# A change to a kernel

A Trainium2 kernel in raw Bass. Each change is traced through the code before it is run; then its result is given, and at the end why.

## The inputs

From the reference program:

~~~python
D_MODEL = 1024
BATCH = 1
SEQ = 1024
DEPTH = 1
DEC_BATCH = 8
DEC_SEQ = 16
PAST_LEN = 512
CHUNK = 64
N_META = 16
CONV_WIDTH = 3
CONV_DIM = D_MODEL
SB_HEADS = 8
SB_HEAD_DIM = D_MODEL // SB_HEADS
SB_DIM = SB_HEADS * SB_HEAD_DIM
Q_BLOCK = 128
EPS = 1e-6
SPLITS = (CONV_DIM, CONV_DIM, CONV_DIM, CONV_DIM, SB_DIM, SB_DIM, SB_DIM, SB_DIM, D_MODEL, D_MODEL)
IN_DIM = sum(SPLITS)
SPLIT_OFFSETS = [int(o) for o in np.cumsum(SPLITS)[:-1]]
kernel_name = "gated_conv_stickbreak_hybrid_step"
_drawn_inputs = setup_inputs
def setup_inputs(seed: int = 0) -> dict:
    key = jax.random.key(seed)
    ks = jax.random.split(key, 16)
    nrm = jax.random.normal
    f32 = jnp.float32
    return {
        "x_prompt": nrm(ks[0], (BATCH, SEQ, D_MODEL), f32),
        "x_sample": nrm(ks[1], (DEC_BATCH, DEC_SEQ, D_MODEL), f32),
        "cache_k": nrm(ks[2], (DEPTH, DEC_BATCH, PAST_LEN, SB_HEADS, SB_HEAD_DIM), f32),
        "cache_v": nrm(ks[3], (DEPTH, DEC_BATCH, PAST_LEN, SB_HEADS, SB_HEAD_DIM), f32),
        "state_conv": nrm(ks[4], (DEPTH, DEC_BATCH, CONV_WIDTH - 1, CONV_DIM), f32),
        "meta_tokens": nrm(ks[5], (N_META, D_MODEL), f32),
        "norm_g": 1.0 + 0.01 * nrm(ks[6], (DEPTH, D_MODEL), f32),
        "w_in": nrm(ks[7], (DEPTH, D_MODEL, IN_DIM), f32) * D_MODEL ** -0.5,
        "b_in": 0.01 * nrm(ks[8], (DEPTH, IN_DIM), f32),
        "q_norm_g": 1.0 + 0.01 * nrm(ks[9], (DEPTH, SB_HEAD_DIM), f32),
        "k_norm_g": 1.0 + 0.01 * nrm(ks[10], (DEPTH, SB_HEAD_DIM), f32),
        "conv_w": nrm(ks[11], (DEPTH, CONV_WIDTH, CONV_DIM), f32) * CONV_WIDTH ** -0.5,
        "w_conv_o": nrm(ks[12], (DEPTH, CONV_DIM, D_MODEL), f32) * CONV_DIM ** -0.5,
        "w_sb_o": nrm(ks[13], (DEPTH, SB_DIM, D_MODEL), f32) * SB_DIM ** -0.5,
        "w_o": nrm(ks[14], (DEPTH, D_MODEL, D_MODEL), f32) * D_MODEL ** -0.5,
    }
def setup_inputs(seed=0):
    import zlib
    import numpy as np
    out = dict(_drawn_inputs(seed))
    spreads = {}
    factors = {'norm_g': 3.89,
     'b_in': 4.118,
     'q_norm_g': 64.0,
     'k_norm_g': 24.748,
     'cache_k': 8.0,
     'cache_v': 8.0,
     'state_conv': 3.353}
    for name, (base, spread) in spreads.items():
        noise = np.random.default_rng([zlib.crc32(name.encode()), seed]).standard_normal(out[name].shape)
        drawn = base * np.exp(spread * noise) if base else spread * noise
        out[name] = __import__('jax').numpy.asarray(drawn.astype(out[name].dtype))
    for name, factor in factors.items():
        out[name] = (out[name] * factor).astype(out[name].dtype)
    return out
~~~

## The kernel

This version passes the check below. Parts that the changes do not touch are left out, as marked.

~~~python
from collections import namedtuple
from contextlib import ExitStack
import concourse.bass as bass
from concourse import mybir
F32 = mybir.dt.float32
F32R = mybir.dt.float32r
BF16 = mybir.dt.bfloat16
ALU = mybir.AluOpType
ACT = mybir.ActivationFunctionType
P = 128
D = 1024
KC = D // P
META, SEQ, NB, DS, PAST = 16, 1024, 8, 16, 512
HEADS, HD = 8, 128
PT = SEQ // P
SAMPLE0 = META + SEQ
TOK = SAMPLE0 + NB * DS
LIVE = TOK - META
TILES = PT + 2
# ... lines 20 to 33 left out
def split_product(pe, out, left, right, ks=range(KC)):
    (lh, ll), (rh, rl) = left, right
    for k in ks:
        pe.matmul(out, lh(k), rh(k), start=k == 0, stop=False)
        pe.matmul(out, lh(k), rl(k), start=False, stop=False)
        mm = pe.matmul(out, ll(k), rh(k), start=False, stop=k == KC - 1)
    return mm
class Group:
    pass
Programs = namedtuple("Programs", "sync gpsimd tensor scalar vector")
class Core:
    def __init__(self, nc, ctx):
        self.nc, self.ctx = nc, ctx
    def sem(self, name):
        return self.ctx.enter_context(self.nc.semaphore(name))
    def sb(self, ctx, name, shape, dt=F32):
        return ctx.enter_context(self.nc.sbuf_tensor(name, shape, dt))
HELD = {}
def hold(eng, sem, value):
    eng.wait_ge(sem, value)
    eng.sem_inc(HELD["waits_held"], 1)
class WeightTiles:
    def __init__(self, c, ctx, name, slots, per_round, after=None, rounds=0):
# ... lines 57 to 71 left out
    def start_pool(self, pool):
        pool.sem_inc(self.lo_ok, self.slots)
    def load(self, sp, i, j, src):
        s = j % self.slots
        sp.wait_ge(self.lo_ok, self.count(i, j) + 1)
        sp.dma_start(self.raw[:, s, :, :], src).then_inc(self.raw_in[s], 16)
# ... lines 78 to 82 left out
    def split_lo(self, pool, i, j):
        s = j % self.slots
        pool.wait_ge(self.hi_ok, self.count(i, j) + 1)
        pool.tensor_tensor(self.lo[:, s, :, :], self.raw[:, s, :, :], self.hi[:, s, :, :].bitcast(F32),
                           ALU.subtract).then_inc(self.lo_ok, 1)
    def ready(self, pe, i, j):
        pe.wait_ge(self.lo_ok, self.count(i, j) + 1 + self.slots)
    def product(self, pe, j, out, right, ks=range(KC)):
        s = j % self.slots
        return split_product(pe, out, (lambda k: self.hi[:, s, k, :], lambda k: self.lo[:, s, k, :]), right, ks)
def x_moving(c, c0, c1):
    return (lambda k: c.xh[:, k, c0:c1], lambda k: c.xl[:, k, c0:c1])
NORM_ORDER = [META_TILE] + list(range(PT + 1))
CHUNK_TILES = [4, 7, 10]
def front(c, d):
# ... lines 98 to 100 left out
    with ExitStack() as ctx:
# ... lines 102 to 105 left out
        last = c.sb(ctx, "last_u", [P, KC, 2 + NB * 2])
# ... lines 107 to 145 left out
    yh_ok = c.sem("yh_ok")
    yl_ok = c.sem("yl_ok")
# ... lines 148 to 171 left out
    def sync(sp, load_qkv, first_loads):
# ... lines 173 to 198 left out
        def two_blocks(i, more):
            for b in range(2):
# ... lines 201 to 204 left out
                if b and not more:
                    sp.wait_ge(yl_ok, 3 * KC)
# ... lines 207 to 265 left out
    def tensor(pe):
        def turn(p):
            n = rows[p]
            pe.wait_ge(normed, p + 1)
            for j in range(2):
                if p:
                    pe.wait_ge(lo_ok, 2 * (p - 1) + j + 1)
                for k in range(4):
                    mm = pe.transpose(c.bank_t[j][:, k * P:k * P + n],
                                      xn[0:n, p % 3, (4 * j + k) * P:(4 * j + k + 1) * P], c.ident[0:n, 0:n])
                mm.then_inc(turned, 1)
        def conv_chunk(i, j, n):
# ... lines 278 to 285 left out
            w.product(pe, j, banks[q % 2][:, 0:c1 - c0], x_moving(c, c0, c1)).then_inc(full, 1)
        pe.wait_ge(made, 3)
        for p in range(TILES):
            turn(p)
            if p == 4:
# ... lines 291 to 294 left out
                for k in range(KC):
                    mm = pe.transpose(c.bank_o[:, 128 + 16 * k:144 + 16 * k], st16[:, k * P:(k + 1) * P],
                                      c.ident[0:16, 0:16])
                mm.then_inc(small_turned, 1)
# ... lines 299 to 314 left out
        for k in range(KC):
            mm = pe.transpose(c.bank_z[0:18, k * P:(k + 1) * P], last[:, k, :], c.ident[:, :])
        mm.then_inc(last_turned, 1)
        def two_blocks(i, first):
            for j in range(6):
                b = 2 * i + j // 3
                wg.ready(pe, i, j)
                for n, (c0, c1) in enumerate(CHL):
# ... lines 323 to 326 left out
                    elif j % 3 == 1:
                        if first and j == 1 and n == 0:
                            pe.wait_ge(yl_ok, 3 * KC)
# ... lines 330 to 334 left out
                    wg.product(pe, j, g_banks[n][:, 0:c1 - c0], right).then_inc(g_full, 1)
# ... lines 336 to 338 left out
    def scalar(act, first_splits):
# ... lines 340 to 363 left out
        def one_conv(i, more):
            def rest_of_y(n):
                c0, c1 = CHL[n]
                hold(act, y_ok, 3 * i + n + 1)
                act.activation(row(yh, i, c0 - META, c1 - META),
                               yt[:, c0 - META:c1 - META], ACT.Copy).then_inc(yh_ok, 1)
# ... lines 370 to 420 left out
        act.wait_ge(yl_ok, 3 * KC)
# ... lines 422 to 424 left out
    def vector(dve):
# ... lines 426 to 433 left out
        def lo(p):
            n, (c0, c1) = rows[p], tile_cols(NORM_ORDER[p])
            for j in range(2):
                dve.wait_ge(hi_ok, 2 * p + j + 1)
                dve.tensor_tensor(c.xl[:, 4 * j:4 * j + 4, c0:c1],
                                  c.bank_t[j][:, :].rearrange("p (k n) -> p k n", k=4)[:, :, 0:n],
                                  c.xh[:, 4 * j:4 * j + 4, c0:c1].bitcast(F32), ALU.subtract).then_inc(lo_ok, 1)
# ... lines 441 to 456 left out
        with dve.Fori(0, KC) as i:
            dve.tensor_copy(us[:, :, 0:2], state[:, bass.ds(i, 1), :].rearrange("p o (b j) -> p (o b) j", j=2)
                            ).then_inc(u_ok, 1)
            for n, (c0, c1) in enumerate(CH):
# ... lines 461 to 464 left out
                mm = dve.scalar_tensor_tensor(out=up[:, c0:e], in0=banks[q % 2][:, 0:e - c0], scalar=bias("h", i),
                                              in1=cs[:, c0:e], op0=ALU.add, op1=ALU.mult)
                if n < 2:
                    mm.then_inc(d_out, 1)
            mm.then_inc(u_ok, 1)
# ... lines 470 to 476 left out
            for r in range(3):
# ... lines 478 to 482 left out
                for dst, src in pairs:
                    if r == 0:
                        dve.tensor_scalar(dst, src, wr, None, ALU.mult).then_inc(tap_ok, 1)
# ... lines 486 to 499 left out
            for n, (c0, c1) in enumerate(CHL):
# ... lines 501 to 507 left out
                dve.wait_ge(yh_ok, 3 * i + n + 1)
                dve.tensor_tensor(row(yl, i, a, b), yt[:, a:b],
                                  row(yh, i, a, b).bitcast(F32), ALU.subtract).then_inc(yl_ok, 1)
        dve.wait_ge(last_turned, 1)
        dve.tensor_copy(last_rows[:, 0:512], c.bank_z[0:18, 0:512]).then_inc(last_out, 1)
        dve.tensor_copy(last_rows[:, 512:1024], c.bank_z[0:18, 512:1024]).then_inc(last_out, 1)
        with dve.Fori(0, KC) as i:
            dve.wait_ge(m_stored, 16 * i + 16)
            for n, (c0, c1) in enumerate(CHL):
                dve.wait_ge(g_full, 9 * i + 3 + n + 1)
                dve.wait_ge(g_ok, 3 * i + n + 1)
                dve.tensor_tensor(outs[:, 0, c0 - META:c1 - META], g_banks[n][:, 0:c1 - c0],
                                  gate[:, c0 - META:c1 - META], ALU.mult).then_inc(m_ok, 1)
    def y_c_used(eng):
        eng.wait_ge(g_full, 9 * (KC - 1) + 6)
    def bank_read(eng, n):
        eng.wait_ge(s_ok, 3 * (KC - 1) + n + 1 + 3)
    def all_stored(eng):
        eng.wait_ge(stored, 32)
        eng.wait_ge(m_stored, 16 * (KC + 1))
        eng.wait_ge(s_stored, 16 * (KC + 1))
    done = Group()
    done.y_c_used, done.bank_read, done.stored = y_c_used, bank_read, all_stored
    return Programs(sync, gpsimd, tensor, scalar, vector), done
ORDER = [7, 6, 5, 4, "samples", 3, 2, 1, 0]
UNITS = len(ORDER)
# ... lines 534 to 542 stand in the diff
    items = ["meta"] + list(range(ORDER[u] + 1))
    return [items[i:i + 4] for i in range(0, len(items), 4)]
def prompt_units_before(u):
    return u - (u > SAMPLE_UNIT)
def groups_before(u):
# ... lines 548 to 554 stand in the diff
    elif slot < UNITS + 1:
        groups = [("a", slot - 1, g) for g in range(len(value_groups(slot - 1)))]
        before += groups[:2]
        if slot <= 3:
            after += [("k", 2 * slot)] + groups[2:] + [("k", 2 * slot + 1)]
        if slot > SAMPLE_UNIT and slot < UNITS:
            after += [("v", 2 * (slot - SAMPLE_UNIT - 1)), ("v", 2 * (slot - SAMPLE_UNIT - 1) + 1)]
        if slot >= 2 and nxt:
            after.append(("x", slot - 2))
        if slot == UNITS and nxt:
            after += [("x", TILES - 2), ("x", TILES - 1)]
    return before, after
def turn_plan(nxt):
# ... lines 568 to 574 stand in the diff
    cache_v = d["cache_v"][0].rearrange("b (n p) h d -> b p n h d", p=P)
    plans = {True: turn_plan(True), False: turn_plan(False)}
    wz, w3, w3h, w3l, bias3, gain, qk, v = buf.wz, buf.w3, buf.w3h, buf.w3l, buf.bias3, buf.gain, buf.qk, buf.v
    qkn, junk, ss, ms, rs, half = buf.qkn, buf.junk, buf.ss, buf.ms, buf.rs, buf.half
    beta, keep, at, ats, kc, vc, kt = buf.beta, buf.keep, buf.at, buf.ats, buf.kc, buf.vc, buf.kt
    qbd, ot, zs = buf.qbd, buf.ot, buf.zs
    y_again = w3[:, :, :].rearrange("p k e -> p (k e)")
# ... lines 582 to 584 left out
    proj_ok, proj_out = c.sem("proj_bank_full"), c.sem("proj_bank_out")
# ... lines 586 to 590 left out
    score_ok, kq_ok = c.sem("scores_ok"), c.sem("cache_scores_ok")
    keep_ok, beta_ok = c.sem("keep_ok"), c.sem("beta_ok")
# ... lines 593 to 596 left out
    qbd_ok = c.sem("q_block_ok")
    zsig_ok = c.sem("z_sig_ok")
# ... lines 599 to 604 stand in the diff
        n = plan[key]
        return FIRST_T + NT * h + n, c.bank_t[n % 2]
    def proj_bank(h, par, n):
        return FIRST_P + NPROJ * h + n, c.bank_p[(FIRST_P + par + n) % 2]
    def z_bank(h, par, n):
        if n:
            return proj_bank(h, par, n - 1)
        return FIRST_P + NPROJ * h - 1, c.bank_p[(FIRST_P + par - 1) % 2]
    def head_block(name, h):
        return bass.ds(h + OFF[name] // P, 1)
    def all_heads(eng, head):
# ... lines 616 to 628 left out
    def load_z(sp, h):
        sp.dma_start(wz.raw[:, 0, :, :], w_cols[:, :, head_block("z_s", h), :]).then_inc(wz.raw_in[0], 16)
    def first_loads(sp):
        load_bias(sp, 0, 0)
        sp.dma_start(gain[:, 0, :], d["q_norm_g"].to_broadcast([P, P])).then_inc(gain_in, 16)
        sp.dma_start(gain[:, 1, :], d["k_norm_g"].to_broadcast([P, P])).then_inc(gain_in, 16)
        load_z(sp, 0)
# ... lines 636 to 640 left out
    def first_splits(act):
        split_qkv_hi(act, 0)
    def sync(sp):
# ... lines 644 to 661 left out
        def head(h, par, pairs, nxt, nxt2):
# ... lines 663 to 667 left out
            for slot in range(UNITS):
# ... lines 669 to 675 left out
                if slot == 1 and nxt2:
                    sp.wait_ge(wz.lo_ok, h + 2 + 1)
                    load_z(sp, h + 2)
                if slot and not nxt and slot < UNITS - 1:
                    k = slot - 1
                    if k == 0:
                        sp.wait_ge(w3_lo, 4 * HEADS)
                        sp.wait_ge(y_stored, 16 * HEADS)
# ... lines 684 to 689 stand in the diff
                if slot and nxt:
                    store(h + 1, 1 - par, slot - 1)
            if nxt:
# ... lines 693 to 706 left out
        sp.wait_ge(wz.lo_ok, 1 + 1)
        load_z(sp, 1)
        for t in range(TILES):
            store(0, 0, t)
        all_heads(sp, head)
# ... lines 712 to 718 stand in the diff
            a = 1 if t == META_TILE else 0
            hold(pool, sq_ok, TILES * h + t + 1)
# ... lines 721 to 723 left out
        def split_qkv_lo(h):
            for j in range(4):
                k = slice(2 * j, 2 * j + 2)
                pool.wait_ge(w3_hi, 4 * h + j + 1)
                pool.tensor_tensor(w3l[:, k, :], w3[:, k, :], w3h[:, k, :].bitcast(F32),
                                   ALU.subtract).then_inc(w3_lo, 1)
        def head(h, par, pairs, nxt, nxt2):
            pool.wait_ge(t_out, FIRST_T + NT * h + 1)
            hold(pool, kq_ok, NB * h + 2)
            pool.tensor_copy(qbd[:, :].rearrange("p (b w) -> p b w", w=P + DS)[:, :, 0:DS],
                             qk[:, par, 0, SAMPLE0:TOK].rearrange("p (b j) -> p b j", j=DS)).then_inc(qbd_ok, 1)
            if nxt:
                split_qkv_lo(h + 1)
                rstd(h + 1, 0)
# ... lines 738 to 743 stand in the diff
        pool.memset(qbd[:, :], 0.0).then_inc(half_ok, 1)
        pool.wait_ge(half_ok, 2)
        split_qkv_lo(0)
        wz.split_lo(pool, 0, 0)
# ... lines 748 to 750 left out
    def tensor(pe):
        def project(h, t, number):
            n, (c0, c1) = rows_of(t), tile_cols(t)
            a = P if t == META_TILE else 0
            num, bank = number
            pe.wait_ge(proj_out, num + 1)
            for j in range(4):
                if t == 0:
                    pe.wait_ge(w3_lo, 4 * h + j + 1)
                mm = split_product(pe, bank[0:n, a:3 * P], (lambda k: c.xh[:, k, c0:c1], lambda k: c.xl[:, k, c0:c1]),
                                   (lambda k: w3h[:, k, a:3 * P], lambda k: w3l[:, k, a:3 * P]), (2 * j, 2 * j + 1))
            mm.then_inc(proj_ok, 1)
        def turn_rows(h, t, number):
            n = rows_of(t)
            num, bank = number
# ... lines 766 to 768 left out
            else:
                pe.wait_ge(t_out, num + 1)
                pe.transpose(bank[:, 0:P], qkn[0:n, t % 2, 0:P], c.ident[0:n, 0:n])
            pe.transpose(bank[:, P:P + n], qkn[0:n, t % 2, P:2 * P], c.ident[0:n, 0:n]).then_inc(t_full, 1)
        def silu_gate(h, n, number, between=None):
            c0, c1 = CHL[n]
            num, bank = number
# ... lines 776 to 785 stand in the diff
                pe.matmul(c.bank_z[:, 0:P], qk[:, par, 0, SAMPLE0:TOK], qk[:, par, 1, SAMPLE0:TOK],
                          start=True, stop=False)
                pe.matmul(c.bank_z[:, 0:P], c.identb[:, :], c.mask_s[:, :], start=False, stop=True).then_inc(score_ok, 1)
# ... lines 789 to 799 stand in the diff
        def turn_cache(h, par, plan, b):
            num, bank = turn_bank(h, plan, ("k", b))
            pe.wait_ge(k_in[b % 2], 16 * (NB // 2 * h + b // 2 + 1))
            pe.wait_ge(t_out, num + 1)
            for n in range(PAST // P):
                mm = pe.transpose(bank[:, n * P:(n + 1) * P], kc[:, b % 2, n, :], c.ident[:, :])
            mm.then_inc(t_full, 1)
# ... lines 807 to 812 left out
        def turn_a(h, par, plan, u, g):
            slot = (par + u) % 2
            num, bank = turn_bank(h, plan, ("a", u, g))
            if g == 0:
                pe.wait_ge(a_ok, UNITS * h + u + 1)
            pe.wait_ge(t_out, num + 1)
            for m, item in enumerate(value_groups(u)[g]):
                if item == "meta":
                    src, n = beta[:, slot, 0:META], META
                elif item == "new":
                    src, n = beta[:, slot, PAST:PAST + P], P
                else:
                    a = item * P + (0 if u == SAMPLE_UNIT else META)
                    src, n = beta[:, slot, a:a + P], P
                mm = pe.transpose(bank[0:n, m * P:(m + 1) * P], src, c.ident[:, :])
            mm.then_inc(t_full, 1)
        def weigh(h, par, plan, u, g):
# ... lines 830 to 833 left out
            for m, item in enumerate(groups[g]):
                t = META_TILE if item == "meta" else item
                n = rows_of(t)
                mm = pe.matmul(c.bank_o[:, 0:P], v[0:n, par, t, :], at[0:n, gg % 2, m * P:(m + 1) * P],
                               start=g == 0 and m == 0, stop=g == len(groups) - 1 and m == len(groups[g]) - 1)
            mm.then_inc(pv_ok, 1)
        def cache_values(h, par, plan, b):
            num, bank = turn_bank(h, plan, ("v", b))
            pe.wait_ge(t_out, num + 1)
            pe.wait_ge(t_out, turn_bank(h, plan, ("a", SAMPLE_UNIT, 1))[0] + 1 + 2)
# ... lines 844 to 846 left out
            for n in range(PAST // P):
                mm = pe.matmul(bank[:, 0:DS], vc[:, b % 2, n, :], ats[:, n * P + b * DS:n * P + (b + 1) * DS],
                               start=False, stop=n == PAST // P - 1)
            mm.then_inc(t_full, 1)
        def head(h, par, pairs, nxt, nxt2):
            plan = plans[nxt]
            pe.wait_ge(t_out, FIRST_T + NT * h + 2)
# ... lines 854 to 906 left out
    def scalar(act):
        def squares(h, t):
            n, s = rows_of(t), t % 2
            act.wait_ge(rows_ok, TILES * h + t + 1)
            for j in range(1 if t == META_TILE else 0, 2):
                mm = act.activation(junk[0:n, j, :], qkn[0:n, s, j * P:(j + 1) * P], ACT.Square,
                                    accum_out=ss[0:n, s, j:j + 1])
            mm.then_inc(sq_ok, 1)
        def copy_rows(q, t, number):
            n, (c0, c1) = rows_of(t), tile_cols(t)
            num, bank = number
            act.wait_ge(t_full, num + 1)
            if t == META_TILE:
                act.activation(qk[:, q, 1, c0:c1], bank[:, P:P + n], ACT.Copy).then_inc(t_out, 1)
# ... lines 921 to 923 left out
        def sigmoids(slot, parts, first, second):
            for m, (dst, scale, sem) in enumerate([(keep, -SCALE, first), (beta, SCALE, second)]):
                for n, (a, e, z) in enumerate(parts):
                    mm = act.activation(dst[:, slot, a:e], z, ACT.Sigmoid, scale=scale)
                if sem is not None:
                    mm.then_inc(sem, 1)
        def betas(h, par, u, plan):
            slot, w = (par + u) % 2, width(u)
            act.wait_ge(score_ok, UNITS * h + u + 1)
            if u == SAMPLE_UNIT:
# ... lines 934 to 939 stand in the diff
            sigmoids(slot, [(META, w, c.bank_z[:, 0:w - META])], keep_ok, beta_ok)
        def copy_cache_k(h, plan, b):
            num, bank = turn_bank(h, plan, ("k", b))
            act.wait_ge(t_full, num + 1)
            act.wait_ge(kq_ok, NB * h + b + 1)
            act.activation(kt[:, b % 2, :], bank[:, :], ACT.Copy).then_inc(t_out, 1)
        def copy_a(h, plan, u, g):
            items, gg = value_groups(u)[g], groups_before(u) + g
            num, bank = turn_bank(h, plan, ("a", u, g))
            act.wait_ge(t_full, num + 1)
            if u == SAMPLE_UNIT:
                a, n = (PAST, P) if items == ["new"] else (0, PAST)
                act.activation(ats[:, a:a + n], bank[:, 0:n], ACT.Copy).then_inc(t_out, 1)
                return
            act.wait_ge(pv_ok, NGROUPS * h + gg + 1)
# ... lines 955 to 958 left out
            act.activation(at[:, gg % 2, a:len(items) * P], bank[:, a:len(items) * P], ACT.Copy).then_inc(t_out, 1)
        def copy_o(h, plan, b):
            num, bank = turn_bank(h, plan, ("v", b))
            act.wait_ge(t_full, num + 1)
            act.activation(ot[:, SEQ + b * DS:SEQ + (b + 1) * DS], bank[:, 0:DS], ACT.Copy).then_inc(t_out, 1)
        def z_sigmoid(h, n, number):
            c0, c1 = CHL[n]
            num, bank = number
# ... lines 967 to 969 left out
        def split_y_hi(k, src):
            act.activation(c.xh[:, k, 0:LIVE], src, ACT.Copy).then_inc(yh_ok, 1)
        def head(h, par, pairs, nxt, nxt2):
# ... lines 973 to 985 left out
            if nxt:
# ... lines 987 to 989 left out
            for slot in range(1, UNITS + 1):
                before, after = slot_steps(slot, nxt)
                if slot < UNITS:
# ... lines 993 to 1000 stand in the diff
                if nxt:
                    squares(h + 1, slot - 1)
                if slot == 1 and nxt:
                    wz.split_hi(act, h + 1, 0)
                if not nxt and slot < UNITS - 1:
                    k = slot - 1
                    act.wait_ge(y_in[k % 2], 16 * (k // 2 + 1))
                    split_y_hi(k, y_again[:, (k % 2) * LIVE:(k % 2 + 1) * LIVE])
            if nxt:
# ... lines 1010 to 1014 left out
            else:
                for n, (a, e) in enumerate(LIVE_CHUNKS):
                    act.wait_ge(y_ok, HEADS + n)
                    act.activation(c.xh[:, HEADS - 1, a:e], ot[:, a:e], ACT.Copy).then_inc(yh_ok, 1)
        act.sem_inc(t_out, 2)
        act.sem_inc(beta_ok, 1)
# ... lines 1021 to 1030 left out
    def vector(dve):
        def rows(h, q, pairs, t, number):
            n, s = rows_of(t), t % 2
            a = P if t == META_TILE else 0
            num, bank = number
            dve.wait_ge(proj_ok, num + 1)
# ... lines 1037 to 1044 left out
        def normalise(h, t):
            n, s = rows_of(t), t % 2
            dve.wait_ge(rstd_ok, TILES * h + t + 1)
            for j in range(1 if t == META_TILE else 0, 2):
                mm = dve.scalar_tensor_tensor(out=qkn[0:n, s, j * P:(j + 1) * P], in0=qkn[0:n, s, j * P:(j + 1) * P],
                                              scalar=rs[0:n, s, j:j + 1], in1=gain[0:n, j, :],
                                              op0=ALU.mult, op1=ALU.mult)
            mm.then_inc(norm_ok, 1)
        def sticks(h, par, u):
            slot, w, n = (par + u) % 2, width(u), UNITS * h + u
            dve.wait_ge(keep_ok, n + 1)
# ... lines 1056 to 1059 left out
            dve.wait_ge(beta_ok, n + 1 + 1)
            dve.tensor_tensor(beta[:, slot, 0:w - 1], beta[:, slot, 0:w - 1], keep[:, slot, 1:w],
                              ALU.mult).then_inc(a_ok, 1)
        def take_o(h, u):
            if u == SAMPLE_UNIT:
# ... lines 1065 to 1067 left out
            a = ORDER[u] * P
            dve.wait_ge(pv_ok, NGROUPS * h + groups_before(u + 1) + 2)
            dve.tensor_copy(ot[:, a:a + P], c.bank_o[:, 0:P]).then_inc(o_out, 1)
        def z_silu(h, n, number):
            c0, c1 = CHL[n]
            z = zs[:, c0 - META:c1 - META]
            dve.wait_ge(zsig_ok, 3 * h + n + 1)
# ... lines 1075 to 1083 stand in the diff
            for n in (1, 2):
                z_silu(h, n, z_bank(h, par, n))
            for slot in range(1, UNITS + 1):
                if slot < UNITS:
                    sticks(h, par, slot)
                if nxt:
                    rows(h + 1, 1 - par, pairs + par, slot - 1, proj_bank(h, par, 2 + slot - 1))
# ... lines 1091 to 1099 stand in the diff
                dve.tensor_tensor(ot[:, a:e], zs[:, a:e], ot[:, a:e], ALU.mult).then_inc(y_ok, 1)
            if nxt:
                rows(h + 1, 1 - par, pairs + par, TILES - 1, proj_bank(h, par, 2 + TILES - 1))
                normalise(h + 1, TILES - 1)
                z_silu(h + 1, 0, proj_bank(h, par, 2 + TILES))
            else:
# ... lines 1106 to 1112 stand in the diff
        for t in range(TILES):
            rows(0, 0, 0, t, (t, c.bank_p[t % 2]))
# ... lines 1115 to 1127 stand in the diff
    o_cols = d["w_o"][0].rearrange("(k p) (n e) -> p k n e", p=P, e=P)
    x_tiles = d["x_prompt"][0].rearrange("(t p) (n e) -> p t n e", p=P, e=P)
# ... lines 1130 to 1133 left out
    ROUNDS = KC // 2
    w, mh, ml, sg, m1, xt, yt, yo = e.w, e.mh, e.ml, e.sg, e.m1, e.xt, e.yt, e.yo
    wo = w.continued(ROUNDS, 2)
# ... lines 1137 to 1146 left out
    stored = [c.sem(f"y_stored{s}") for s in range(2)]
    so_banks = [c.bank_p[0], c.bank_p[1], c.bank_o, c.bank_z[:, 0:512], c.bank_z[:, 512:1024], c.bank_s[:, :]]
# ... lines 1149 to 1154 stand in the diff
            sp.dma_start(sg[:, s, :], d["sgate"][n].rearrange("o p n -> (o p) n")).then_inc(g_in[s], 16)
            sp.dma_start(m1[:, s, :], d["m1"][n].rearrange("o p n -> (o p) n")).then_inc(m_in[s], 16)
        def load_x(i, s):
# ... lines 1158 to 1165 stand in the diff
        with sp.Fori(0, ROUNDS - 1) as i:
            for s in range(2):
                w.load(sp, i + 1, s, so_cols[:, :, bass.ds(2 * i + 2 + s, 1), :])
                sp.wait_ge(ml_ok, 6 * i + 3 * s + 3)
                load_parts(i + 1, s)
        for s in range(2):
            sp.sem_inc(stored[s], 32)
            wo.load(sp, 0, s, o_cols[:, :, s, :])
            if s == 0:
                sp.wait_ge(ml_ok, 1)
            load_x(0, s)
        def one_pair(i, more):
            for s in range(2):
                n = bass.ds(2 * i + s, 1)
                if more:
                    wo.load(sp, i + 1, s, o_cols[:, :, bass.ds(2 * i + 2 + s, 1), :])
                sp.wait_ge(added, 6 * i + 3 * s + 3 + 6)
                sp.dma_start(y_tiles[:, :, n, :].rearrange("p t o e -> p t (o e)"), yo[:, s, 0:PT, :]).then_inc(stored[s], 16)
                sp.dma_start(ys_rows[:, n, :].rearrange("p o e -> p (o e)"), yo[:, s, PT, :]).then_inc(stored[s], 16)
                if more:
                    load_x(i + 1, s)
        with sp.Fori(0, ROUNDS - 1) as i:
            one_pair(i, True)
        one_pair(ROUNDS - 1, False)
# ... lines 1190 to 1197 stand in the diff
        w.split_hi(act, 0, 0)
        w.split_hi(act, 0, 1)
# ... lines 1200 to 1224 left out
    def vector(dve):
        dve.sem_inc(gated, 6)
        with dve.Fori(0, ROUNDS) as i:
            for s in range(2):
                def low(n):
                    a, b = chunks[n]
                    dve.wait_ge(mh_ok, 6 * i + 3 * s + n + 1)
                    dve.tensor_tensor(row(ml, 2 * i + s, a, b), m1[:, s, a:b],
                                      row(mh, 2 * i + s, a, b).bitcast(F32), ALU.subtract).then_inc(ml_ok, 1)
# ... lines 1234 to 1244 left out
        with dve.Fori(0, ROUNDS) as i:
            for s in range(2):
                dve.wait_ge(x_in[s], 32 * i + 32)
                dve.wait_ge(stored[s], 32 * i + 32)
                for g, (a, b) in enumerate(groups):
# ... lines 1250 to 1256 stand in the diff
                for n, (a, b) in enumerate(chunks):
# ... lines 1258 to 1265 stand in the diff
                    mm.then_inc(so_full, 1)
        merge_pair(0, True)
        with pe.Fori(1, ROUNDS) as i:
            merge_pair(i, False)
        def product(i, s, first=False):
            wo.ready(pe, i, s)
            for n, (a, b) in enumerate(chunks):
                if first:
                    pe.wait_ge(ml_ok, 6 * (ROUNDS - 1) + 3 + n + 1)
                else:
                    pe.wait_ge(copied, 6 * i + 3 * s + n + 1 - 3)
                wo.product(pe, s, o_banks[n][:, 0:b - a],
                           (lambda k: mh[:, k, a:b], lambda k: ml[:, k, a:b])).then_inc(full, 1)
        def turn(i, s):
            for g, (a, b) in enumerate(groups):
                pe.wait_ge(copied, 6 * i + 3 * s + (2, 3, 3)[g])
                pe.wait_ge(added, 6 * i + 3 * s + g + 1 + 3)
                for t in range(a, b):
                    mm = pe.transpose(turn_banks[g][:, (t - a) * P:(t - a + 1) * P], yt[:, s, t * P:(t + 1) * P],
                                      c.ident[:, :])
                mm.then_inc(turned, 1)
        product(0, 0, first=True)
        with pe.Fori(0, ROUNDS - 1) as i:
            product(i, 1)
            turn(i, 0)
            product(i + 1, 0)
            turn(i, 1)
# ... lines 1293 to 1299 stand in the diff
        e.mh = c.sb(low, "m_hi", [P, KC, LIVE], F32R)
        with ExitStack() as parts:
            e.sg = c.sb(parts, "gate_s", [P, 2, LIVE])
            e.m1 = c.sb(parts, "m_part", [P, 2, LIVE])
        e.yt = c.sb(low, "y_turned", [P, 2, LIVE])
# ... lines 1305 to 1336 left out
def build(nc, d):
# ... lines 1338 to 1340 left out
    with ExitStack() as ctx:
        c = Core(nc, ctx)
        HELD["waits_held"] = c.sem("waits_held")
        c.bank_z = ctx.enter_context(nc.psum_tensor("bank_z", [P, 2 * 512], F32))
        c.bank_s = ctx.enter_context(nc.psum_tensor("bank_s", [P, 512], F32))
        c.bank_p = [ctx.enter_context(nc.psum_tensor(f"bank_p{i}", [P, 512], F32)) for i in range(2)]
        c.bank_t = [ctx.enter_context(nc.psum_tensor(f"bank_t{i}", [P, 512], F32)) for i in range(2)]
        c.bank_o = ctx.enter_context(nc.psum_tensor("bank_o", [P, 512], F32))
        c.ident, c.identb = c.sb(ctx, "ident", [P, P]), c.sb(ctx, "ident_bf16", [P, P], BF16)
        c.mask, c.mask_s = c.sb(ctx, "mask", [P, P], BF16), c.sb(ctx, "mask_samples", [P, P], BF16)
        c.bias = c.sb(ctx, "bias_turned", [P, 80])
        c.xh = c.sb(ctx, "x_hi", [P, KC, TOK], F32R)
# ... lines 1353 to 1366 stand in the diff
                middle.gpsimd(pool)
                last.gpsimd(pool)
            @block.tensor
# ... lines 1370 to 1376 stand in the diff
                middle.scalar(act)
                last.scalar(act)
            @block.vector
            def _(dve):
                first.vector(dve)
                middle.vector(dve)
                last.vector(dve)
INPUTS = ["x_prompt", "x_sample", "cache_k", "cache_v", "state_conv", "meta_tokens", "norm_g", "w_in", "b_in",
          "q_norm_g", "k_norm_g", "conv_w", "w_conv_o", "w_sb_o", "w_o"]
OUTPUTS = [("y_prompt", (1, SEQ, D)), ("y_sample", (NB, DS, D)), ("k_prompt", (1, 1, SAMPLE0, HEADS, HD)),
           ("v_prompt", (1, 1, SAMPLE0, HEADS, HD)), ("conv_prompt", (1, 1, 2, D)),
# ... lines 1388 to 1403 left out
~~~

## The check

Each version is built for the chip and then run in the instruction-level simulator with its race detector on. The run must end, and the outputs must be finite and agree with the reference within bounds. A version can fail by a data race, a semaphore race, a deadlock, NaN or inf, wrong values, a read of memory that it has not written, or a refusal by the build. The simulator fills memory that was never written with NaN and refuses most reads of bytes that still belong to an earlier tile.

## Change 1, to the kernel above

~~~diff
--- before.py
+++ after.py
@@ -534,9 +534,11 @@
 SAMPLE_UNIT = ORDER.index("samples")
 PROMPT_UNITS = UNITS - 1
 FIRST_P, NPROJ = TILES + 1, TILES + 3
-FIRST_T, NT, NGROUPS = TILES, 50, 14
+FIRST_T, NT, NGROUPS = TILES, 44, 14
 def width(u):
     return PAST + P if u == SAMPLE_UNIT else META + P * (ORDER[u] + 1)
+def meta_apart(u):
+    return u != SAMPLE_UNIT and (P * (ORDER[u] + 1)) % 512 == 0
 def value_groups(u):
     if u == SAMPLE_UNIT:
         return [["new"], [0, 1, 2, 3]]
@@ -548,7 +550,7 @@
     return sum(len(value_groups(v)) for v in range(u) if v != SAMPLE_UNIT)
 def slot_steps(slot, nxt):
     before, after = [], []
-    if slot < UNITS and slot != SAMPLE_UNIT:
+    if slot < UNITS and meta_apart(slot):
         before.append(("m", slot))
     if slot == 0:
         before += [("k", 0), ("k", 1)]
@@ -568,7 +570,7 @@
     order = [step for slot in range(UNITS + 1) for part in slot_steps(slot, nxt) for step in part]
     assert not nxt or len(order) == NT
     return {key: n for n, key in enumerate(order)}
-def attention(c, d, buf, front_stored, split_next):
+def attention(c, d, buf, front_stored, following):
     w_cols = d["w_in"][0].rearrange("(k p) (n e) -> p k n e", p=P, e=P)
     b_cols = d["b_in"].rearrange("o (n e) -> o n e", e=P)
     cache_k = d["cache_k"][0].rearrange("b (n p) h d -> b p n h d", p=P)
@@ -599,6 +601,7 @@
     y_ok, y_stored = c.sem("y_s_ok"), c.sem("y_s_stored")
     y_in = [c.sem(f"y_s_in{s}") for s in range(2)]
     yh_ok, yl_ok = c.sem("y_s_hi_ok"), c.sem("y_s_lo_ok")
+    y_last_ok = c.sem("last_y_s_lo_ok")
     def rows_of(t):
         return META if t == META_TILE else P
     def turn_bank(h, plan, key):
@@ -684,6 +687,9 @@
                     if k >= 2:
                         sp.wait_ge(yl_ok, k - 1)
                     sp.dma_start(y_again[:, (k % 2) * LIVE:(k % 2 + 1) * LIVE], d["ys"][k]).then_inc(y_in[k % 2], 16)
+                if slot == UNITS - 3 and not nxt:
+                    sp.wait_ge(proj_ok, FIRST_P + NPROJ * (HEADS - 1))
+                    following.first_loads(sp)
                 if slot > SAMPLE_UNIT:
                     for b in range(2):
                         next_cache("v", load_v, 2 * (slot - SAMPLE_UNIT - 1) + b)
@@ -712,7 +718,6 @@
         for s in range(2):
             sp.wait_ge(k_stored[s], 16 * (HEADS * TILES // 2 + 1))
             sp.wait_ge(v_stored[s], 16 * (HEADS * TILES // 2 + 1))
-        sp.wait_ge(proj_ok, FIRST_P + NPROJ * (HEADS - 1))
     def gpsimd(pool):
         def rstd(h, t):
             n, s = rows_of(t), t % 2
@@ -738,6 +743,15 @@
                 wz.split_lo(pool, h + 1, 0)
                 for t in range(1, TILES):
                     rstd(h + 1, t)
+            else:
+                following.weights.start_pool(pool)
+                for k in range(HEADS - 1):
+                    pool.wait_ge(yh_ok, k + 1)
+                    pool.tensor_tensor(c.xl[:, k, 0:LIVE], y_again[:, (k % 2) * LIVE:(k % 2 + 1) * LIVE],
+                                       c.xh[:, k, 0:LIVE].bitcast(F32), ALU.subtract).then_inc(yl_ok, 1)
+                    if k == HEADS - 3:
+                        following.weights.split_lo(pool, 0, 0)
+                following.weights.split_lo(pool, 0, 1)
         wz.start_pool(pool)
         front_stored.y_c_used(pool)
         pool.memset(half[:, :], -0.5).then_inc(half_ok, 1)
@@ -776,10 +790,10 @@
             if n == 0:
                 wz.ready(pe, h, 0)
             pe.wait_ge(proj_out, num + 1)
-            wz.product(pe, 0, bank[:, 0:c1 - c0], x_moving(c, c0, c1), range(KC // 2))
+            wz.product(pe, 0, bank[:, 0:c1 - c0], x_moving(c, c0, c1), range(KC - 2))
             if between:
                 between()
-            wz.product(pe, 0, bank[:, 0:c1 - c0], x_moving(c, c0, c1), range(KC // 2, KC)).then_inc(proj_ok, 1)
+            wz.product(pe, 0, bank[:, 0:c1 - c0], x_moving(c, c0, c1), range(KC - 2, KC)).then_inc(proj_ok, 1)
         def scores(h, par, u, plan):
             pe.wait_ge(beta_ok, UNITS * h + u + 1)
             if u == SAMPLE_UNIT:
@@ -789,11 +803,14 @@
                 return
             b = ORDER[u]
             q = qk[:, par, 0, META + b * P:META + (b + 1) * P]
-            w, diag = P * (b + 1), b * P
+            skip = META if meta_apart(u) else 0
+            w = META + P * (b + 1) - skip
             for a in range(0, w, 512):
                 e = min(a + 512, w)
-                mm = pe.matmul(c.bank_z[:, a:e], q, qk[:, par, 1, META + a:META + e], start=True, stop=e < w)
-            pe.matmul(c.bank_z[:, diag:w], c.identb[:, :], c.mask[:, :], start=False, stop=True).then_inc(score_ok, 1)
+                pe.matmul(c.bank_z[:, a:e], q, qk[:, par, 1, skip + a:skip + e], start=True, stop=e < w)
+            pe.matmul(c.bank_z[:, w - P:w], c.identb[:, :], c.mask[:, :], start=False, stop=True).then_inc(score_ok, 1)
+            if not skip:
+                return
             num, bank = turn_bank(h, plan, ("m", u))
             pe.wait_ge(t_out, num + 1)
             pe.matmul(bank[:, 0:META], q, qk[:, par, 1, 0:META], start=True, stop=True).then_inc(t_full, 1)
@@ -934,6 +951,9 @@
                 act.wait_ge(kq_ok, NB * h + NB + 2)
                 sigmoids(slot, [(0, PAST, c.bank_s[:, :]), (PAST, PAST + P, c.bank_z[:, 0:P])], keep_ok, beta_ok)
                 return
+            if not meta_apart(u):
+                sigmoids(slot, [(0, w, c.bank_z[:, 0:w])], keep_ok, beta_ok)
+                return
             num, bank = turn_bank(h, plan, ("m", u))
             act.wait_ge(t_full, num + 1)
             sigmoids(slot, [(0, META, bank[:, 0:META])], None, t_out)
@@ -993,8 +1013,8 @@
                     betas(h, par, slot, plan)
                 for step in before:
                     turned(step)
-                if slot == UNITS - 1 and not nxt:
-                    split_next(act)
+                if slot == UNITS - 2 and not nxt:
+                    following.first_splits(act)
                 for step in after:
                     if slot < UNITS or step[1] < TILES - 2:
                         turned(step)
@@ -1075,9 +1095,6 @@
             dve.scalar_tensor_tensor(out=z, in0=number[1][:, 0:c1 - c0],
                                      scalar=c.bias[:, head_block("z_s", h)], in1=z,
                                      op0=ALU.add, op1=ALU.mult).then_inc(proj_out, 1)
-        def split_y_lo(k, src):
-            dve.wait_ge(yh_ok, k + 1)
-            dve.tensor_tensor(c.xl[:, k, 0:LIVE], src, c.xh[:, k, 0:LIVE].bitcast(F32), ALU.subtract).then_inc(yl_ok, 1)
         def head(h, par, pairs, nxt, nxt2):
             plan = plans[nxt]
             sticks(h, par, 0)
@@ -1091,9 +1108,6 @@
                 take_o(h, slot - 1)
                 if nxt:
                     normalise(h + 1, slot - 1)
-                elif slot < UNITS - 1:
-                    k = slot - 1
-                    split_y_lo(k, y_again[:, (k % 2) * LIVE:(k % 2 + 1) * LIVE])
             dve.wait_ge(o_out, PROMPT_UNITS * h + PROMPT_UNITS + 1)
             dve.wait_ge(t_out, turn_bank(h, plan, ("v", NB - 1))[0] + 1 + 2)
             for a, e in [(0, LIVE)] if nxt else LIVE_CHUNKS:
@@ -1106,7 +1120,7 @@
                 for n, (a, e) in enumerate(LIVE_CHUNKS):
                     dve.wait_ge(yh_ok, HEADS + n)
                     dve.tensor_tensor(c.xl[:, HEADS - 1, a:e], ot[:, a:e], c.xh[:, HEADS - 1, a:e].bitcast(F32),
-                                      ALU.subtract).then_inc(yl_ok, 1)
+                                      ALU.subtract).then_inc(y_last_ok, 1)
         dve.sem_inc(proj_out, 2)
         dve.sem_inc(o_out, 1)
         dve.wait_ge(gain_in, 32)
@@ -1115,13 +1129,13 @@
             normalise(0, t)
         z_silu(0, 0, (TILES, c.bank_p[TILES % 2]))
         all_heads(dve, head)
-    def y_split(pe, n):
-        pe.wait_ge(yl_ok, HEADS + n)
-    def raw_y_split(sp):
-        sp.wait_ge(yl_ok, HEADS - 1)
+    def last_y_split(pe, n):
+        pe.wait_ge(y_last_ok, n + 1)
+    def y_split(eng):
+        eng.wait_ge(yl_ok, HEADS - 1)
     heads = Group()
     heads.load_qkv, heads.first_loads, heads.first_splits = load_qkv, first_loads, first_splits
-    heads.raw_y_split, heads.y_split = raw_y_split, y_split
+    heads.y_split, heads.last_y_split = y_split, last_y_split
     return Programs(sync, gpsimd, tensor, scalar, vector), heads
 def merge_and_output(c, d, e):
     so_cols = d["w_sb_o"][0].rearrange("(k p) (n e) -> p k n e", p=P, e=P)
@@ -1149,6 +1163,9 @@
     o_banks = [c.bank_p[0], c.bank_p[1], c.bank_o]
     turn_banks = [c.bank_t[0], c.bank_t[1], c.bank_z[:, 0:512]]
     chunks = LIVE_CHUNKS
+    def first_loads(sp):
+        for s in range(2):
+            w.load(sp, 0, s, so_cols[:, :, s, :])
     def sync(sp, parts_free):
         def load_parts(i, s):
             n = bass.ds(2 * i + s, 1)
@@ -1158,8 +1175,6 @@
             n = bass.ds(2 * i + s, 1)
             sp.dma_start(xt[:, s, 0:PT, :], x_tiles[:, :, n, :].rearrange("p t o e -> p t (o e)")).then_inc(x_in[s], 16)
             sp.dma_start(xt[:, s, PT, :], xs_rows[:, n, :].rearrange("p o e -> p (o e)")).then_inc(x_in[s], 16)
-        for s in range(2):
-            w.load(sp, 0, s, so_cols[:, :, s, :])
         parts_free(sp)
         for s in range(2):
             load_parts(0, s)
@@ -1190,8 +1205,7 @@
         for s in range(2):
             sp.wait_ge(stored[s], 32 * (ROUNDS + 1))
     def gpsimd(pool):
-        w.start_pool(pool)
-        with pool.Fori(0, 2 * ROUNDS) as i:
+        with pool.Fori(1, 2 * ROUNDS) as i:
             w.split_lo(pool, i, 0)
             w.split_lo(pool, i, 1)
     def first_splits(act):
@@ -1250,7 +1264,7 @@
                     dve.wait_ge(turned, 6 * i + 3 * s + g + 1)
                     dve.tensor_tensor(yo[:, s, a:b, :], turn_banks[g][:, 0:(b - a) * P].rearrange("p (t e) -> p t e", e=P),
                                       xt[:, s, a:b, :], ALU.add).then_inc(added, 1)
-    def tensor(pe, y_split):
+    def tensor(pe, y_split, last_y_split):
         def merge_pair(i, first):
             for s in range(2):
                 w.ready(pe, i, s)
@@ -1258,8 +1272,10 @@
                     out, y = so_banks[3 * s + n][:, 0:b - a], x_moving(c, a, b)
                     pe.wait_ge(gated, 6 * i + 3 * s + n + 1)
                     if first and s == 0:
+                        if n == 0:
+                            y_split(pe)
                         w.product(pe, s, out, y, range(KC - 1))
-                        y_split(pe, n)
+                        last_y_split(pe, n)
                         mm = w.product(pe, s, out, y, range(KC - 1, KC))
                     else:
                         mm = w.product(pe, s, out, y)
@@ -1293,7 +1309,9 @@
         product(ROUNDS - 1, 1)
         turn(ROUNDS - 1, 0)
         turn(ROUNDS - 1, 1)
-    return Programs(sync, gpsimd, tensor, scalar, vector), first_splits
+    first = Group()
+    first.weights, first.first_loads, first.first_splits = w, first_loads, first_splits
+    return Programs(sync, gpsimd, tensor, scalar, vector), first
 def late_buffers(c):
     b, e = Group(), Group()
     with ExitStack() as low:
@@ -1353,14 +1371,14 @@
         c.xl = c.sb(ctx, "x_lo", [P, KC, TOK], F32R)
         first, front_done = front(c, d)
         buf, end = late_buffers(c)
-        last, first_so_splits = merge_and_output(c, d, end)
-        middle, heads = attention(c, d, buf, front_done, first_so_splits)
+        last, first_of_last = merge_and_output(c, d, end)
+        middle, heads = attention(c, d, buf, front_done, first_of_last)
         with nc.Block() as block:
             @block.sync
             def _(sp):
                 first.sync(sp, heads.load_qkv, heads.first_loads)
                 middle.sync(sp)
-                last.sync(sp, heads.raw_y_split)
+                last.sync(sp, heads.y_split)
             @block.gpsimd
             def _(pool):
                 first.gpsimd(pool)
@@ -1370,7 +1388,7 @@
             def _(pe):
                 first.tensor(pe)
                 middle.tensor(pe)
-                last.tensor(pe, heads.y_split)
+                last.tensor(pe, heads.y_split, heads.last_y_split)
             @block.scalar
             def _(act):
                 first.scalar(act, heads.first_splits)
~~~

### Trace

1. Hunks in order.
   - NT goes from 50 to 44, and `meta_apart` is added.
   - `slot_steps` emits "m" only for apart units.
   - `attention` takes `following`, and semaphore `y_last_ok` is new.
   - SP calls `following.first_loads` at slot 6 of the last head, behind the moved `proj_ok` wait.
   - Pool takes the seven y lo splits (`c.xl`, `yl_ok`), `start_pool`, and the w splits (0,0) and (0,1).
   - `silu_gate` splits its k range at 6.
   - `scores` and `betas` put the meta columns into `bank_z`.
   - ACT splits the next weights at slot 7.
   - DVE loses `split_y_lo`, and its last split increments `y_last_ok`.
   - `y_split` and `last_y_split` replace the old waits.
   - In merge, `first_loads` is lifted out, the pool loop starts at 1, and PE gains a wait.

2. Does 44 match? `(P*(b+1)) % 512 == 0` holds for b=7 and b=3, so there are 2 m steps. k gives 8, v gives 8, x gives 10. The prompt "a" groups for b=7..0 are 3,2,2,2,2,1,1,1 = 14, and the samples add 2. 2+8+8+10+16 = 44. With eight m steps the sum is the old 50. 44 is even, so `c.bank_t[n % 2]` keeps alternating across heads, and `FIRST_T` is 10.

3. Bank reuse in the turn banks. ACT starts with `sem_inc(t_out, 2)`. PE waits `t_out >= num + 1`, so outs 0..num-2 have finished and the previous user of that bank is evacuated. Every removed "m" loses one `t_full`, one `t_out` and one plan number together: `scores` returns at `if not skip`, `betas` returns at `if not meta_apart(u)`, and `slot_steps` uses the same test. Slot 0 (b=7) keeps its m, so its preamble is unaffected. The PE head body is left out; relative order in the plan is unchanged.

4. Shapes in `scores`.
   - b=6: w = 16+896 = 912, chunks 0:512 and 512:912, mask at 784:912.
   - b=4: w = 656, chunks 0:512 and 512:656, mask at 528:656, inside the second bank.
   - b=2: w = 400, one chunk, mask at 272:400.
   - b=0: w = 144, mask at 16:144.
   - b=7 and b=3: skip = 16, w = 1024 and 512, masks at 896:1024 and 384:512.

   No mask crosses 512. The start matmul has set the written bits of its columns, so the mask adds. Keys come from `skip + a`, so column 0 is key `skip` (meta key 0 for a joined unit) and column w-P is key META+b*P, which lines up with the query block. `stop=e < w` raises no doubt: `last_mm` has no effect on the bits, and the mask matmul closes the last chunk.

5. `betas` for a joined unit reads `bank_z[:, 0:w]` into `keep` and `beta` columns 0:w, the same destinations as the former two parts. `keep_ok` and `beta_ok` each rise once, on the last instruction of their function. `sticks` waits `n + 1` and `n + 1 + 1`, unchanged. PE rewrites `bank_z` only after `beta_ok >= UNITS*h+u+1`; with the initial 1, that means all earlier betas.

6. Did the removed `t_full` wait guard `keep`/`beta` slot reuse? Unit u overwrites the slot of u-2. ACT ran `copy_a` for u-2 at slot u-1, waiting for `t_full`. Those transposes follow `a_ok`, which follows the DVE use. Only unit 0 has a third group, and it is handled in slot 1. Ordered without the m step.

7. `silu_gate`: range(6) then range(6,8). start falls at k=0 and stop at k=7, with the same sum. It closes.

8. Pool y splits. `y_again` is a view of `w3`, 3072 columns against 2*1152 = 2304 used. All operands are in SBUF, and the op is the subtract that Pool already runs in `split_lo`, so GpSimd is legal here. k=0 waits `yh_ok >= 1`, k=3 waits 4, k=6 waits 7, and ACT raises one each at slots 1..7. SP reloads a half for k=2 after `yl_ok >= 1` and for k=6 after 5. ACT's read of that half precedes pool's through `yh_ok`. Can PE still be reading `c.xl` for z of head 7? `yh_ok` comes from ACT writing `c.xh`, needing the same gate products finished; the `z_sigmoid` wait is in left-out lines.

9. Deadlock around slots 6 and 7 of the last head. `start_pool` puts `lo_ok` at 2 before pool's loop. SP slot 6: the y load k=5 needs `yl_ok >= 4`, then `proj_ok >= 11+13*7 = 102`, the end of head 6's projections, then loads needing `lo_ok` 1 and 2. ACT slot 7 waits for those loads and raises `hi_ok`. Pool stops after k=5 for `hi_ok`. The y load k=6 of SP slot 7 needs `yl_ok >= 5`, already given by k=4. ACT then splits k=6, pool continues with k=6 and split (0,1). No cycle.

10. Which bytes does merge's `w` take? Its allocation is left out. Raw, hi and lo at 8 KiB each make 24 KiB, the size of `w3h` plus `w3l`, and the printed guard is `proj_ok` 102, after which no project reads them. The load now precedes the final `k_stored`/`v_stored` waits; whether those sources share bytes with `w` is not visible. ACT's hi write and pool's lo write follow the load through `raw_in` and `hi_ok`.

11. Removed DVE ordering. `yl_ok >= 7` used to imply DVE had passed `take_o(h, 6)`, and now it implies pool and ACT. SP uses it before loading `sg`/`m1`. The old value also left DVE slot 8 pending, so live `keep`, `beta`, `zs` and `ot` could hardly be covered. The y halves are read only by ACT and pool, both covered.

12. PE in merge. The first product reads `c.xl` k=0..6 after `y_split(pe)` at `yl_ok >= 7`, the new pool edge. k=7 is read after `y_last_ok >= n+1`, with three DVE increments. `bank_o` is written at n=2, after `y_last_ok >= 2`, which lies behind DVE's last `take_o`. `bank_z` comes with s=1, later still. Each of `yl_ok` and `y_last_ok` has one incrementing engine.

13. Pool weight rounds: (0,0) and (0,1) run in attention, and Fori(1, 8) gives the rest, so none is doubled or missed. `lo_ok` keeps its order on pool, and the initial `start_pool` moved rather than repeated.

14. Weighing: nothing printed fails. The riskiest new access is the early load of merge weights over retired buffers, closed by `sp.wait_ge(proj_ok, FIRST_P + NPROJ * (HEADS - 1))` as far as the layout can be inferred. The pool's writes of `c.xl` are closed by `yh_ok` before and `y_split(pe)` after. A pass is forecast, with the residual risk a data race in the hidden overlay.

Verdict before the run: it passes the check (chance of passing: 83 in 100).

### Result

The version passed the check.

## Why change 1 passed

A near version failed with a data race:

~~~text
RaceCondition: Single-core race (core 0)
READ(x_lo) without proper synchronization with prior op WRITE(x_lo) which is Pool instruction #309, but this READ is only synchronized with Pool instructions through #308.
Prior Instruction I-1608 :  PL TensorTensor wait:S[y_s_hi_ok]>=7 out=[dt.float32r@x_lo_set+7008:[[9344, 128], [1, 1152]]] in=[dt.float32@wqkv_raw_set:[[3072, 128], [1, 1152]], dt.float32@x_hi_set+7008:[[9344, 128], [1, 1152]]] op=AluOpType.subtract  update:S[y_s_lo_ok]++1
[cut]
~~~

From that version to this one:

~~~diff
--- before.py
+++ after.py
@@ -1130,12 +1130,11 @@
         z_silu(0, 0, (TILES, c.bank_p[TILES % 2]))
         all_heads(dve, head)
-    def y_split(pe, n):
-        pe.wait_ge(yl_ok, HEADS - 1)
+    def last_y_split(pe, n):
         pe.wait_ge(y_last_ok, n + 1)
-    def raw_y_split(sp):
-        sp.wait_ge(yl_ok, HEADS - 1)
+    def y_split(eng):
+        eng.wait_ge(yl_ok, HEADS - 1)
     heads = Group()
     heads.load_qkv, heads.first_loads, heads.first_splits = load_qkv, first_loads, first_splits
-    heads.raw_y_split, heads.y_split = raw_y_split, y_split
+    heads.y_split, heads.last_y_split = y_split, last_y_split
     return Programs(sync, gpsimd, tensor, scalar, vector), heads
 def merge_and_output(c, d, e):
@@ -1266,5 +1265,5 @@
                     dve.tensor_tensor(yo[:, s, a:b, :], turn_banks[g][:, 0:(b - a) * P].rearrange("p (t e) -> p t e", e=P),
                                       xt[:, s, a:b, :], ALU.add).then_inc(added, 1)
-    def tensor(pe, y_split):
+    def tensor(pe, y_split, last_y_split):
         def merge_pair(i, first):
             for s in range(2):
@@ -1274,6 +1273,8 @@
                     pe.wait_ge(gated, 6 * i + 3 * s + n + 1)
                     if first and s == 0:
+                        if n == 0:
+                            y_split(pe)
                         w.product(pe, s, out, y, range(KC - 1))
-                        y_split(pe, n)
+                        last_y_split(pe, n)
                         mm = w.product(pe, s, out, y, range(KC - 1, KC))
                     else:
@@ -1378,5 +1379,5 @@
                 first.sync(sp, heads.load_qkv, heads.first_loads)
                 middle.sync(sp)
-                last.sync(sp, heads.raw_y_split)
+                last.sync(sp, heads.y_split)
             @block.gpsimd
             def _(pool):
@@ -1388,5 +1389,5 @@
                 first.tensor(pe)
                 middle.tensor(pe)
-                last.tensor(pe, heads.y_split)
+                last.tensor(pe, heads.y_split, heads.last_y_split)
             @block.scalar
             def _(act):
~~~

The riskiest edge is between Pool and PE on `c.xl`. Pool now writes k=0..6, and the first merge product reads them with `range(KC - 1)`. The `y_split(pe)` call before it, which does `eng.wait_ge(yl_ok, HEADS - 1)`, needs `yl_ok` at 7. Only the seventh Pool subtract, k=6, gives that.

On PE, the near version waited for `yl_ok` only inside `y_split(pe, n)`, after that product. Its message names a Pool write at x_lo+7008, which is 6 * 1168 and so k=6, with `y_s_hi_ok` at 7. The reader was synchronized only through Pool #308. That is likely `split_lo(pool, 0, 0)`, issued after k=5 and awaited by `w.ready(pe, i, s)`; #309 is k=6. The reading PE instruction is cut from the message, so the product is the likely reader.

Before the change, DVE wrote these bytes. `sticks` of unit 8 followed the k=6 split on DVE, whose queue is strict FIFO, and `turn_a` waited for its `a_ok`. That incidental edge likely covered the read. It went when the writes moved to Pool.

The deciding rule is in the message and the code: a read of another engine's compute write, with no barrier or explicit drain between, needs a wait that covers, directly or through other waits, the increment on its writer or on a later compute instruction of the writer's engine. The near order on a chip is not run.

The trace in hindsight. Step 12 decided it: it places the k=0..6 reads after `yl_ok >= 7`, the "new pool edge", and k=7 after `y_last_ok`. The recounts agree: 44 turns, `proj_ok` 102, 24 KiB of merge weights. Step 14 ranked the early weight load first and the `c.xl` edge second; the near run shows the second as the one that breaks. Steps 8, 10 and 11 rested on left-out lines: the `z_sigmoid` wait, the buffer overlay and the sources of the last stores. The pass settles these doubts for the simulator's race detector only.

To carry over. When writes move to another engine, check each reader's wait before its first read, including reads formerly ordered only through the old engine's later increments. A wait placed between two halves of a product protects only the second half.
